# A change to a kernel

A Trainium2 kernel in raw Bass. Each change is traced through the code before it is run; then its result is given, and at the end why.

## The inputs

From the reference program:

~~~python
D_MODEL = 1024
BATCH = 1
SEQ = 512
DEPTH = 2
DEC_BATCH = 8
DEC_SEQ = 8
PAST_LEN = 4096
PAGE_SIZE = 128
N_META = 16
RET_HEADS = 4
RET_DK = 256
RET_DV = 512
RET_QK = RET_HEADS * RET_DK
RET_V = RET_HEADS * RET_DV
CHUNK = 128
ROPE_BASE = 10000.0
LRU_WIDTH = 1536
LRU_BLOCKS = 16
LRU_BLOCK = LRU_WIDTH // LRU_BLOCKS
CONV_W = 4
LRU_C = 8.0
EPS = 1e-6
SPLIT_IDX = (RET_QK,
             2 * RET_QK,
             2 * RET_QK + RET_V,
             2 * RET_QK + 2 * RET_V,
             2 * RET_QK + 2 * RET_V + LRU_WIDTH,
             2 * RET_QK + 2 * RET_V + 2 * LRU_WIDTH,
             2 * RET_QK + 2 * RET_V + 2 * LRU_WIDTH + D_MODEL)
IN_COLS = 2 * RET_QK + 2 * RET_V + 2 * LRU_WIDTH + 2 * D_MODEL
kernel_name = "hybrid_retention_rglru_meta_step"
_drawn_inputs = setup_inputs
def setup_inputs(seed: int = 0) -> dict:
    key = jax.random.key(seed)
    ks = jax.random.split(key, 24)
    f32 = jnp.float32
    a0 = jax.random.uniform(ks[12], (DEPTH, LRU_WIDTH), f32, 0.9, 0.999)
    return {
        "x_prompt": jax.random.normal(ks[0], (BATCH, SEQ, D_MODEL), f32),
        "x_sample": jax.random.normal(ks[1], (DEC_BATCH, DEC_SEQ, D_MODEL), f32),
        "state_ret": 0.3 * jax.random.normal(ks[2], (DEPTH, DEC_BATCH, RET_HEADS, RET_DK, RET_DV), f32),
        "state_conv": jax.random.normal(ks[3], (DEPTH, DEC_BATCH, CONV_W - 1, LRU_WIDTH), f32),
        "state_rglru": 0.5 * jax.random.normal(ks[4], (DEPTH, DEC_BATCH, LRU_WIDTH), f32),
        "meta_tokens": jax.random.normal(ks[5], (N_META, D_MODEL), f32),
        "ln_gain": 1.0 + 0.02 * jax.random.normal(ks[6], (DEPTH, D_MODEL), f32),
        "w_in": jax.random.normal(ks[7], (DEPTH, D_MODEL, IN_COLS), f32) * D_MODEL ** -0.5,
        "conv_w": jax.random.normal(ks[8], (DEPTH, CONV_W, LRU_WIDTH), f32) * CONV_W ** -0.5,
        "conv_b": 0.01 * jax.random.normal(ks[9], (DEPTH, LRU_WIDTH), f32),
        "w_r": jax.random.normal(ks[10], (DEPTH, LRU_BLOCKS, LRU_BLOCK, LRU_BLOCK), f32) * LRU_BLOCK ** -0.5,
        "b_r": 0.01 * jax.random.normal(ks[11], (DEPTH, LRU_WIDTH), f32),
        "w_i": jax.random.normal(ks[13], (DEPTH, LRU_BLOCKS, LRU_BLOCK, LRU_BLOCK), f32) * LRU_BLOCK ** -0.5,
        "b_i": 0.01 * jax.random.normal(ks[14], (DEPTH, LRU_WIDTH), f32),
        "lru_lambda": jnp.log(a0) - jnp.log1p(-a0),
        "gn_gain": 1.0 + 0.02 * jax.random.normal(ks[15], (DEPTH, RET_V), f32),
        "w_a": jax.random.normal(ks[16], (DEPTH, RET_V, D_MODEL), f32) * RET_V ** -0.5,
        "w_b": jax.random.normal(ks[17], (DEPTH, LRU_WIDTH, D_MODEL), f32) * LRU_WIDTH ** -0.5,
        "w_o": jax.random.normal(ks[18], (DEPTH, D_MODEL, D_MODEL), f32) * D_MODEL ** -0.5,
        "final_gain": 1.0 + 0.02 * jax.random.normal(ks[19], (D_MODEL,), f32),
    }
def setup_inputs(seed=0):
    import zlib
    import numpy as np
    out = dict(_drawn_inputs(seed))
    spreads = {}
    factors = {'b_r': 23.056, 'b_i': 8.0, 'gn_gain': 6.314, 'final_gain': 8.029}
    for name, (base, spread) in spreads.items():
        noise = np.random.default_rng([zlib.crc32(name.encode()), seed]).standard_normal(out[name].shape)
        drawn = base * np.exp(spread * noise) if base else spread * noise
        out[name] = __import__('jax').numpy.asarray(drawn.astype(out[name].dtype))
    for name, factor in factors.items():
        out[name] = (out[name] * factor).astype(out[name].dtype)
    return out
~~~

## The kernel

This version passes the check below. Parts that the changes do not touch are left out, as marked.

~~~python
import concourse.bass as bass
from concourse import mybir
from contextlib import ExitStack
import numpy as np
D_MODEL, DEPTH, SEQ, N_META = 1024, 2, 512, 16
DEC_BATCH, DEC_SEQ, PAST_LEN = 8, 8, 4096
HEADS, DK, DV = 4, 256, 512
LRU, LRU_BLOCK, CONV_W, LRU_C = 1536, 96, 4, 8.0
EPS, ROPE_BASE = 1e-6, 10000.0
P = 128
TP = N_META + SEQ
TS = DEC_BATCH * DEC_SEQ
# ... lines 13 to 22 left out
RING = 4
# ... lines 24 to 92 left out
        decay[h] = np.where(x >= 0, np.exp(log_g[h] * np.maximum(x, 0)), 0) * scale
        d = r[None, :] - r[:, None]
        ok = (d >= 0) & (seq[None, :] == seq[:, None])
        c[:TAIL, C_D4 + h * TAIL:C_D4 + (h + 1) * TAIL] = np.where(ok, np.exp(log_g[h] * np.maximum(d, 0)), 0) * scale
        for j in range(4):
            c[:, C_KD + h * TB + j] = np.exp(log_g[h] * (TP - 1 - P * j - p)) * scale
        c[:TAILP, C_KD + h * TB + 4] = np.exp(log_g[h] * (TAILP - 1 - r[:TAILP])) * scale
        c[TAILP:TAIL, C_KD + h * TB + 4] = np.exp(log_g[h] * (DEC_SEQ - 1 - (r[TAILP:] - TAILP) % DEC_SEQ)) * scale
        c[:, C_GQ + h * DEC_SEQ:C_GQ + (h + 1) * DEC_SEQ] = np.exp(log_g[h] * (np.arange(DEC_SEQ) + 1))
        decay[h][:, LATE:] = np.exp(log_g[h] * (np.arange(LATE, TP) - (TP - 1)))
        c[:, C_G8 + h] = np.exp(log_g[h] * DEC_SEQ)
    c[:, C_ID:C_ID + P] = np.eye(P)
    decay[HEADS] = decay[0]
    return c, decay
class Phase:
    def __init__(self, before, passes, units, jobs):
        ring = [name for name, _ in jobs if name[0] != "apart"]
        self.passes, self.units, self.count = passes, units, len(ring)
        self.job0, self.unit0, self.full0 = before
        self.index, self.ends, self.nth = {name: n for n, name in enumerate(ring)}, {}, {}
        full = done = 0
        for name, ends in jobs:
            self.ends[name] = ends
            if ends:
                done += ends
            else:
                full += 1
            self.nth[name] = done if ends else full
        self.full = full
        assert done == units and len(ring) % RING == 0 and units % RING == 0
        self.after = (self.job0 + passes * len(ring), self.unit0 + passes * units, self.full0 + passes * full)
def halves(name, ends):
    return [((name, 0), 0), ((name, 1), ends)]
def phases():
    r = []
    for t in range(4):
        r += halves(("proj", t), 1)
    r += [(("apart", u), 1) for u in range(3)] + [(("v", j), j // 3) for j in range(4)]
    for t in range(8, 11):
        slot = [(("grown", t - 8, i), 0) for i in range(2)]
        if t == 8:
            r += halves(("proj", t), 1) + slot
        elif t == 9:
            r += [((("proj", t), 0), 0)] + slot + [((("proj", t), 1), 1)]
        else:
            r += [((("proj", t), 0), 0)]
        if t == 9:
            r += [(("score", n), 0) for n in range(len(SCORE_JOBS))]
    r += [(("inner", j), 0) for j in range(4)] + [((("proj", 10), 1), 1)]
    r += [(("oT", c), 0) for c in range(4)] + [((("proj", 11), 0), 0), (("oT", 4), 0), ((("proj", 11), 1), 1)]
    for m in range(0, 8, 2):
        r += [((("wa", m + i), n), n * i) for n in range(2) for i in range(2)]
    l = []
    for g in range(2):
        def apart(which):
            return [(("apart", g, which, gate, n), 0) for gate in range(2) for n in range(2)]
        for t in range(5):
            l += halves(("proj", g, t), 1)
        l += apart(0) + halves(("proj", g, 5), 1) + apart(1)
        for gate in range(2):
            l += halves(("gate", g, 3, gate), 0)
        l += apart(2)
    four = [x for t in range(4) for x in halves(("proj", t), 1)]
    b = []
    for m in range(8):
        b += halves(("wb", m), (12 * (m + 1)) // 8 - (12 * m) // 8)
    out = {}
    at = (0, 0, 0)
    for name, passes, units, jobs in (("R", HEADS, 16, r), ("L", 2, 12, l), ("GA", 2, 4, four), ("B", 1, 12, b),
                                      ("O", 2, 4, four)):
        out[name] = Phase(at, passes, units, jobs)
        at = out[name].after
    return out, at
PH, (JOBS_LAYER, UNITS_LAYER, FULL_LAYER) = phases()
UNITS = DEPTH * UNITS_LAYER
B_AT = PH["B"].unit0
TILE_PAIRS = KT // 2
PRODUCTS = 7
PART_UNITS = TILE_PAIRS * PRODUCTS
PART_RING = 2 * RING
# ... lines 173 to 184 stand in the diff
    return (part_place(n) + RING * l) % PART_RING
def stored(u):
    l, at = divmod(u, UNITS_LAYER)
    return l * STORED_LAYER + (at if at < B_AT else at + KT)
assert PART_UNITS % PART_RING == RING and UNITS_LAYER % RING == 0 and B_AT % RING == 0
def trunk(nc, x_in, w_units, gate_w, packs, final_gain, consts, decay, state_ret,
          y_out, ret_p, ret_s, conv_out, h_out):
    f32, f32r = mybir.dt.float32, mybir.dt.float32r
    ALU, ACT = mybir.AluOpType, mybir.ActivationFunctionType
    MUL, ADD, SUB = ALU.mult, ALU.add, ALU.subtract
    ds = bass.ds
    ctx = ExitStack()
    with ctx:
        top = [nc.sbuf_base]
        def keep(name, shape, dt=f32):
            at = (top[0] + 31) // 32 * 32
            top[0] = at + int(np.prod(shape[1:])) * 4
            return nc.alloc_sbuf_tensor_at(name, shape, dt, offset=at)
        def alias(name, of_offset, shape, dt=f32):
            return nc.alloc_sbuf_tensor_at(name, shape, dt, offset=of_offset)
        xn_hi, xn_lo = keep("xn_hi", [P, KT, T], f32r), keep("xn_lo", [P, KT, T], f32r)
        w_hi = keep("w_hi", [P, RING, 1024], f32r)
        top[0] = (top[0] + 31) // 32 * 32
        w_raw = alias("w_raw", top[0], [P, RING, 1024])
        w_lo = keep("w_lo", [P, RING, 1024], f32r)
        acc = keep("acc", [P, KT, T])
        cst = keep("cst", [P, C_W])
        dec = keep("dec", [P, TP])
        lp = keep("lp", [P, L_W])
        fgain = keep("fgain", [P, KT])
        gn_half = keep("gn_half", [P, HEADS * 4])
        lam_c, lam_nc = keep("lam_c", [P, LT]), keep("lam_nc", [P, LT])
        tiny = keep("tiny", [P, 6, LT])
        conv_new = keep("conv_new", [P, LT, SEQS, 3])
        h_new = keep("h_new", [P, LT, SEQS])
        minus_half = keep("minus_half", [P, 8])
        eps = minus_half[:, TB:TB + 1]
        h_first = keep("h_first", [P, DEC_BATCH])
        spare = keep("spare", [P, 8])
        ones = keep("ones", [P, P])
        region = (top[0] + 31) // 32 * 32
        def place(plan, start):
            at, out = start, {}
            for name, shape, dt in plan:
                at = (at + 31) // 32 * 32
                out[name] = (at, nc.alloc_sbuf_tensor_at(name, shape, dt, offset=at))
                at += int(np.prod(shape[1:])) * 4
            assert at <= nc.sbuf_usable_end, (at, nc.sbuf_usable_end)
            return out
        R = place([("qk", [P, 4, T], f32), ("qk_hi", [P, 4, T], f32r), ("vo", [P, TB * 512], f32),
                   ("vtok_lo", [P, TB, DV], f32r), ("vtok_hi", [P, TB, DV], f32r),
                   ("ktok", [P, TB, DK], f32), ("ktok_hi", [P, TB, DK], f32r),
                   ("kst", [P, 2, DK], f32r), ("vst", [P, 2, DV], f32r), ("kst3", [P, DK], f32r),
                   ("sc", [P, SC_W], f32), ("sc_hi", [P, SC_W], f32r),
                   ("qt", [P, 2, 2 * P], f32), ("qt_hi", [P, 2, 2 * P], f32r), ("qx", [P, 2, QUAD], f32),
                   ("stats", [P, TB, 6], f32), ("mv", [P, TB, 2], f32),
                   ("rstd_gn", [P, TB], f32),
                   ("zz", [P, 4, T], f32), ("qz", [P, 2, DEC_BATCH * QUAD], f32), ("S", [P, S_RING, 2, DV], f32)], region)
        qk, vo, vtok_lo, vtok_hi, ktok, ktok_hi, kst, vst, kst3, sc, sc_hi, zz, qz, S = (
            R[n][1] for n in ("qk", "vo", "vtok_lo", "vtok_hi", "ktok", "ktok_hi", "kst", "vst", "kst3",
                              "sc", "sc_hi", "zz", "qz", "S"))
        assert R["qk_hi"][0] == R["qk"][0] + 4 * T * 4
        qk_lohi = alias("qk_lohi", R["qk"][0], [P, 2, 4, T], f32r)
        qk_lo, qk_hi = qk_lohi[:, 0, :, :], qk_lohi[:, 1, :, :]
        ktok_lo = alias("ktok_lo", R["ktok"][0], [P, TB, DK], f32r)
        sc_lo = alias("sc_lo", R["sc"][0], [P, SC_W], f32r)
        oa = alias("oa", R["qk"][0], [P, 4, T])
        oa_lo = alias("oa_lo", R["qk"][0], [P, 4, T], f32r)
        oa_hi = alias("oa_hi", R["qk_hi"][0], [P, 4, T], f32r)
        rot = alias("rot", R["zz"][0], [P, 2, T])
        so_far = []
        for stage, n in enumerate(("qk", "qk_hi")):
            so_far.append((alias(f"sofar_hi{stage}", R[n][0], [P, 2, DV], f32r),
                           alias(f"sofar_lo{stage}", R[n][0] + 2 * DV * 4, [P, 2, DV], f32r)))
        s512 = alias("s512", R["qk"][0], [P, 2, DV])
        tails = alias("tails", R["ktok"][0], [P, DV])
        assert 4 * DV <= 4 * T
        Sp = alias("Sp", R["sc"][0], [P, 2, DV])
        assert 2 * DV <= 2 * SC_W
        qt, qt_hi, qx = R["qt"][1], R["qt_hi"][1], R["qx"][1]
# ... lines 265 to 268 left out
        Lr = place([("ob", [P, LT, T], f32), ("xpad", [P, 3, XPAD], f32), ("ct", [P, 624], f32),
# ... lines 270 to 280 left out
        Mr = place([("ob_hi", [P, LT, T], f32r), ("xT", [P, KT, T], f32)], Lr["xpad"][0])
# ... lines 282 to 292 left out
        Nr = place([("sq", [P, 2, T], f32), ("sqs", [P, KT // 2, T], f32)], region)
        sq, sqs = (Nr[n][1] for n in ("sq", "sqs"))
        assert region + (2 + KT // 2) * T * 4 <= R["vo"][0]
        Xr = place([("xg_hi", [P, KT, T], f32r), ("xg_lo", [P, KT, T], f32r)], R["vo"][0])
# ... lines 297 to 311 left out
        pair = [ctx.enter_context(nc.psum_tensor(f"bank{i}", [P, 2 * 512], f32)) for i in range(RING // 2)]
        pair += [ctx.enter_context(nc.psum_tensor(n, [P, 2 * 512], f32)) for n in ("sums", "last")]
        bank = [pair[i // 2][:, i % 2 * 512:i % 2 * 512 + 512] for i in range(RING)]
# ... lines 315 to 322 left out
        unit_in = [sem(f"unit_in{i}") for i in range(RING)]
        unit_hi, unit_lo, unit_done = sem("unit_hi"), sem("unit_lo"), sem("unit_done")
        psum_full = sem("psum_full")
        bank_free = [sem(f"bank_free{i}") for i in range(RING)]
# ... lines 327 to 367 left out
        part_in = [sem(f"part_in{i}") for i in range(PART_RING)]
        s1_in, s3_in = [sem("s1_in0"), sem("s1_in1")], [sem("s3_in0"), sem("s3_in1")]
        part_sum, part_hi, part_lo, part_done = sem("part_sum"), sem("part_hi"), sem("part_lo"), sem("part_done")
# ... lines 371 to 383 left out
        def psum_of(ph, name):
            return bank[PH[ph].index[name] % RING]
        def freed(ph, name):
            return bank_free[PH[ph].index[name] % RING]
        def wait_bank(eng, ph, l, it, name):
            p = PH[ph]
            n = p.index[name]
            eng.wait_ge(bank_free[n % RING], l * (JOBS_LAYER // RING) + it * (p.count // RING)
                        + ((p.job0 + n) // RING + 1))
# ... lines 393 to 398 left out
            return sum(each[:n]) + sum(1 for j in range(k + 1) if j % GROUP[n])
        def is_value(u):
            at = u % UNITS_LAYER
            return at < HEADS * 16 and 4 <= at % 16 < 8
        def arrived(u):
            return 16 * sum(2 if is_value(n) else 1 for n in range(u + 1) if slot(n) == slot(u))
        def unit_of(ph, l, it, i):
            p = PH[ph]
            return l * UNITS_LAYER + it * p.units + p.unit0 + i
        def part_arrived(l, n):
            return 16 * sum(1 for m in range(l + 1) for k in range(PART_UNITS)
                            if (m < l or part_place(k) <= part_place(n)) and part_slot(m, k) == part_slot(l, n))
        def part_of(tile, l, n):
            at = part_slot(l, n)
            return tile[:, at // 2, at % 2 * 4 * P:at % 2 * 4 * P + 4 * P]
        def v_bank(j):
            return psum_of("R", ("v", j)) if j < 4 else v_last
        def split_hi(act, ph, l, it, i):
            u = unit_of(ph, l, it, i + AHEAD)
            if u >= UNITS:
                return
            act.wait_ge(unit_in[slot(u)], arrived(u))
            act.activation(w_hi[:, slot(u), :], w_raw[:, slot(u), :], ACT.Copy).then_inc(unit_hi, 1)
        def split_lo(dve, ph, l, it, i):
            u = unit_of(ph, l, it, i + AHEAD)
            if u >= UNITS:
                return
            dve.wait_ge(unit_hi, u + 1)
            dve.tensor_tensor(w_lo[:, slot(u), :], w_raw[:, slot(u), :], w_hi[:, slot(u), :].bitcast(f32),
                              SUB).then_inc(unit_lo, 1)
        block = ctx.enter_context(nc.Block())
        @block.sync
        def _(sp):
            def load_x(n):
                a, b = LOADS[n]
                sp.dma_start(acc[:, a:b, :].rearrange("p k t -> p (k t)"), x_in[:, a * T:b * T])\
                    .then_inc(x_init[n], 16)
            def load_unit(i):
                sp.dma_start(w_raw[:, i, :], w_units[i]).then_inc(unit_in[i], 16)
            load_x(0)
            sp.dma_start(w_raw[:, 0, 0:4 * P], w_units[0][:, 0:4 * P]).then_inc(first_in, 16)
            load_x(1)
            load_x(2)
            sp.dma_start(w_raw[:, 0, 4 * P:8 * P], w_units[0][:, 4 * P:8 * P]).then_inc(unit_in[0], 16)
            load_x(3)
            load_unit(1)
            load_x(4)
            sp.dma_start(cst[:, 0:C_D4], consts[:, 0:C_D4]).then_inc(trig_in, 16)
            load_unit(2)
            sp.dma_start(cst[:, C_D4:C_W], consts[:, C_D4:C_W]).then_inc(const_in, 16)
            load_unit(3)
            sp.dma_start(fgain[:, :], final_gain).then_inc(const_in, 16)
            sp.wait_ge(zero_ready, 1)
            sp.dma_start(k_scr[:, 3], kst3[0:TAIL, :].bitcast(f32)).then_inc(scr_in, 16)
            for n in range(2):
                sp.dma_start(v_scr[:, 3, :, n * DK:n * DK + DK], kst3[0:TAIL, :].bitcast(f32)).then_inc(vscr_in, 16)
            def key_rows(hh):
                sp.wait_ge(ktok_ready, hh + 1)
                if hh:
                    sp.wait_ge(st_in, hh * 64)
                for n, src in enumerate((ktok_hi, ktok_lo, ktok_hi)):
                    sp.dma_start(k_scr[:, n], src[0:TAIL, 4, :].bitcast(f32)).then_inc(scr_in, 16)
            def key_stack(hh):
                if hh % HEADS == 0:
                    sp.wait_ge(zero_ready, hh // HEADS + 1)
                sp.wait_ge(scr_in, 16 + hh * 48 + 48)
                sp.dma_start(kst[:, :, :].bitcast(f32), stacked(k_scr)).then_inc(st_in, 16)
                sp.dma_start(kst3[0:STACK * TAILP, :].bitcast(f32), k_scr[0:2].rearrange("s p r e -> (s p r) e"))\
                    .then_inc(st_in, 16)
            def value_rows(hh):
                sp.wait_ge(vth_ready, hh * TB + 1)
                for n in range(2):
                    sp.dma_start(v_scr[:, n], vtok_hi[0:TAIL, 4, :].bitcast(f32)).then_inc(vscr_in, 16)
                sp.wait_ge(v_tail_ready, hh + 1)
                sp.dma_start(v_scr[:, 2], vtok_lo[0:TAIL, 4, :].bitcast(f32)).then_inc(vscr_in, 16)
            def value_stack(hh):
                sp.wait_ge(vscr_in, 32 + hh * 48 + 48)
                sp.dma_start(vst[:, :, :].bitcast(f32), stacked(v_scr)).then_inc(st_in, 16)
                sp.dma_start(vst3[0:STACK * TAILP, :].bitcast(f32), v_scr[0:2].rearrange("s p r e -> (s p r) e"))\
                    .then_inc(st_in, 16)
# ... lines 479 to 490 stand in the diff
            for u in range(RING, UNITS):
                l, at = u // UNITS_LAYER, u % UNITS_LAYER
# ... lines 493 to 499 stand in the diff
                    n = at % 16 - 4
                    for i in range(2):
                        k = 2 * n + i
                        sp.dma_start(w_raw[:, slot(u), i * DV:i * DV + DV].rearrange("p (c w) -> p c w", c=4),
                                     w_units[stored(u) - n:stored(u) - n + 4, :, k * P:k * P + P]
                                     .rearrange("c p w -> p c w")).then_inc(unit_in[slot(u)], 16)
                else:
                    sp.dma_start(w_raw[:, slot(u), :], w_units[stored(u)]).then_inc(unit_in[slot(u)], 16)
                if at < HEADS * 16:
                    hh = l * HEADS + at // 16
                    if at % 16 == 9:
                        key_rows(hh)
                    elif at % 16 == 10:
                        value_rows(hh)
                        key_stack(hh)
                        value_stack(hh)
            for n, (a, b) in enumerate(cut(DEPTH - 1)):
                for k in range(0, KT, 2):
                    sp.wait_ge(y_ready, n * (KT // 2) + k // 2 + 1)
                    sp.dma_start(y_out.rearrange("p (k t) -> p k t", k=KT)[:, k:k + 2, a:b], yT[:, k:k + 2, a:b])\
                        .then_inc(y_stored, 16)
            sp.wait_ge(y_stored, 16 * KT)
        @block.gpsimd
        def _(pool):
            pool.memset(eps[:, :], EPS)
            pool.memset(minus_half[:, 0:TB], -0.5)
            pool.drain().then_inc(eps_ready, 1)
            pool.wait_ge(x_init[len(LOADS) - 1], 16)
            pool.dma_start(lp[:, KT:L_W], packs[0][:, KT:L_W]).then_inc(lp_in, 16)
            pool.dma_start(dec[:, :], decay[0]).then_inc(dec_in, 16)
            def power(tiles, rows, n):
                pool.wait_ge(var_ready, n)
                pool.tensor_tensor(rstd_gn[0:rows, tiles], mv[0:rows, tiles, 1], minus_half[0:rows, tiles],
                                   ALU.pow).then_inc(rsd_ready, 1)
            for l in range(0, DEPTH):
                if l >= 1:
                    pool.wait_ge(x_ready, l * KT)
                pool.memset(qx[:, :, :], 0.0).then_inc(qz_clear, 1)
                pool.memset(qz[:, :, :], 0.0).then_inc(qz_clear, 1)
                pool.memset(kst3[:, :].bitcast(f32), 0.0)
                pool.drain().then_inc(zero_ready, 1)
                if l == 0:
                    pool.wait_ge(std_ready, 2)
                for h in range(0, HEADS):
                    hh = l * HEADS + h
                    def uses(slot):
                        return len(range(slot, DEC_BATCH, S_RING))
                    def load_state(n):
                        s, b = n % S_RING, ORDER[n]
                        src = state_ret[ds(l, 1), b, ds(h, 1), :].rearrange("l h (c p) e -> p (l h c) e", c=2)
                        pool.dma_start(S[:, s, :, :], src).then_inc(s_in[s], 16)
                    def store_state(n):
                        s, b = n % S_RING, ORDER[n]
                        dst = ret_s[ds(l, 1), b, ds(h, 1), :].rearrange("l h (c p) e -> p (l h c) e", c=2)
                        pool.dma_start(dst, S[:, s, :, :]).then_inc(s_out[s], 16)
                    for n in range(S_RING):
                        load_state(n)
                    if h == 0:
                        for k in range(KT):
                            pool.wait_ge(xnh_ready, l * KT + k + 1)
                            apart(pool)
                            pool.tensor_tensor(xn_lo[:, k, :], xnf[:, k % 2, :], xn_hi[:, k, :].bitcast(f32), SUB)\
                                .then_inc(xn_ready, 1)
                        pool.drain()
                    pool.wait_ge(ktok_ready, hh + 1)
                    pool.memset(vst3[STACK * TAILP:P, :].bitcast(f32), 0.0)
                    pool.drain().then_inc(rest_ready, 1)
                    for pair in range(S_RING // PAIRED):
                        pool.wait_ge(s_upd, hh * (DEC_BATCH // PAIRED) + (pair + 1))
                        apart(pool)
                        for n in range(pair * PAIRED, pair * PAIRED + PAIRED):
                            store_state(n)
                        for n in range(pair * PAIRED, pair * PAIRED + PAIRED):
                            pool.wait_ge(s_out[n], (hh * uses(n) + 1) * 16)
                            apart(pool)
                            load_state(n + S_RING)
                    power(slice(0, 4), P, hh * 2 + 1)
                    power(slice(4, 5), P, hh * 2 + 2)
                    pool.wait_ge(on_ready, hh * 2 + 2)
                    for k in range(3):
# ... lines 580 to 608 left out
                def mixes(g):
                    gg = l * GROUPS + g
                    pool.wait_ge(gw_free, l * 6 + g + 2)
                    for tiles_done, parts in ((2, ((0, 0, 96, 128), (0, 1, 0, 96), (1, 1, 64, 128))), (3, ((1, 2, 0, 64),))):
                        for which, ready in enumerate((xch_ready, xcl_ready)):
# ... lines 614 to 635 left out
                for two in range(TILE_PAIRS):
                    for part, (m, k), landed in ((S1, (1, 1), s1_in), (S3, (0, 0), s3_in)):
                        n = two * PRODUCTS + part
                        pool.wait_ge(part_in[part_slot(l, n)], part_arrived(l, n))
                        pool.dma_start(part_of(w_raw, l, n), w_units[l * STORED_LAYER + B_AT + 2 * two + m]
# ... lines 641 to 657 left out
        def _(act):
# ... lines 659 to 705 left out
            for l in range(0, DEPTH):
# ... lines 707 to 711 left out
                for h in range(0, HEADS):
# ... lines 713 to 789 left out
                    for k, piece in enumerate(pieces(l)):
# ... lines 791 to 808 left out
                def xb(it, g, t):
# ... lines 810 to 816 left out
                    for n, (a, b) in enumerate(HALVES):
# ... lines 818 to 838 left out
                def tanh_zl(it, g, t):
# ... lines 840 to 846 left out
                    for n, (a, b) in enumerate(cut(l)):
# ... lines 848 to 851 left out
                def gates(it, g, which):
                    for gate, (dst, bias) in enumerate(((rr, L_BR), (ii, L_BI))):
                        if which == 3:
                            name = (("gate", g, 3, gate), 1)
                            both = pair[PH["L"].index[name] % RING // 2]
# ... lines 857 to 928 left out
                def part_high(two, part):
                    n = two * PRODUCTS + part
                    if part == S1:
                        act.wait_ge(s1_in[two % 2], 16 * (l * (TILE_PAIRS // 2) + two // 2 + 1))
                    elif part == S3:
                        act.wait_ge(s3_in[two % 2], 16 * (l * (TILE_PAIRS // 2) + two // 2 + 1))
                    elif part in (S2, S4):
                        act.wait_ge(part_sum, (l * TILE_PAIRS + two) * 2 + (1 if part == S2 else 2))
# ... lines 937 to 944 left out
                def keep_sum(two, product, ps, to, ready):
                    act.wait_ge(part_done, l * PART_UNITS + two * PRODUCTS + product + 1)
# ... lines 947 to 957 left out
                part_high(0, A11)
                part_high(0, S1)
# ... lines 960 to 963 left out
                part_high(0, S2)
                part_high(0, A12)
# ... lines 966 to 969 left out
                for two in range(TILE_PAIRS):
                    x, more = bank[two % 2], two + 1 < TILE_PAIRS
                    keep_sum(two, A11, x, 0, snap1_ready)
                    keep_sum(two, S1, bank[2], 1, snap5_ready)
                    part_high(two, S3)
                    keep_sum(two, S2, x, 2, snapu_ready)
                    part_high(two, S4)
                    part_high(two, A22)
# ... lines 978 to 980 left out
                    if more:
                        part_high(two + 1, A11)
# ... lines 983 to 987 left out
                    if more:
                        part_high(two + 1, S1)
# ... lines 990 to 992 left out
                    if more:
                        part_high(two + 1, S2)
                        part_high(two + 1, A12)
# ... lines 996 to 999 left out
                    act.wait_ge(part_done, l * PART_UNITS + two * PRODUCTS + A22 + 1)
# ... lines 1001 to 1032 left out
            for n, (a, b) in enumerate(cut(DEPTH - 1)):
# ... lines 1034 to 1042 left out
        def _(dve):
# ... lines 1044 to 1049 left out
            for i in range(RING):
# ... lines 1051 to 1068 left out
            for n, (a, b) in enumerate(LOADS):
# ... lines 1070 to 1086 left out
            for l in range(0, DEPTH):
# ... lines 1088 to 1113 left out
                for h in range(0, HEADS):
# ... lines 1115 to 1155 left out
                    for i in range(11):
                        turn = rot_k if h == 0 and i == 3 else rot
                        if i < 4:
                            at = i // 2 * 2
                            for n, (a, b) in enumerate(cut(l) if i < 2 else HALVES):
# ... lines 1161 to 1246 left out
                        if i == 7:
                            for n, j in enumerate(VALUE_ORDER[1:]):
# ... lines 1249 to 1370 left out
                    for two in range(KT // 2):
                        for n, (a, b) in enumerate(cut(l)):
# ... lines 1373 to 1433 left out
                def silu(it, g, t):
                    gg = l * GROUPS + it * 2 + g
                    for n, (a, b) in enumerate(cut(l)):
# ... lines 1437 to 1532 left out
                def part_low(two, part):
                    n = two * PRODUCTS + part
                    dve.wait_ge(part_hi, l * PART_UNITS + n + 1)
                    dve.tensor_tensor(part_of(w_lo, l, n), part_of(w_raw, l, n), part_of(w_hi, l, n).bitcast(f32),
                                      SUB).then_inc(part_lo, 1)
                def part_add(two, part, other):
                    n, m = two * PRODUCTS + part, two * PRODUCTS + other
                    dve.wait_ge(part_in[part_slot(l, n)], part_arrived(l, n))
                    if other == S1:
# ... lines 1542 to 1545 left out
                def both_sums(two, product, ps, kept, ready, to, tile, a, b):
                    dve.wait_ge(part_done, l * PART_UNITS + two * PRODUCTS + product + 1)
# ... lines 1548 to 1569 left out
                part_low(0, A11)
                part_add(0, S2, S1)
                part_low(0, S1)
                right_low(2, mix2_lo[:, :, 0:wide], of_right(mix2), mix2_hi[:, :, 0:wide])
                part_add(0, S4, S2)
                part_low(0, S2)
                part_low(0, A12)
                right_low(3, edge_lo[:, :, 0:wide], of_right(edge), edge_hi[:, :, 0:wide])
                for two in range(TILE_PAIRS):
# ... lines 1579 to 1583 left out
                    part_low(two, S3)
                    part_low(two, S4)
                    both_sums(two, A12, bank[3], 0, snap1_ready, c11_ready, 2 * two, a0, b0)
                    part_low(two, A22)
                    both_sums(two, S3, x, 1, snap5_ready, c22_ready, 2 * two + 1, a1, b1)
                    if more:
                        part_low(two + 1, A11)
                    else:
                        split_lo(dve, "B", l, 0, 0 - AHEAD)
                    both_sums(two, S4, bank[2], 2, snapu_ready, c12_ready, 2 * two, a1, b1)
                    if more:
                        part_add(two + 1, S2, S1)
                        part_low(two + 1, S1)
                        part_add(two + 1, S4, S2)
                        part_low(two + 1, S2)
                        part_low(two + 1, A12)
# ... lines 1600 to 1615 left out
                for m in range(KT):
                    for n, (a, b) in enumerate(cut(l)):
# ... lines 1618 to 1690 left out
        def _(pe):
# ... lines 1692 to 1714 left out
            def project_first(ph, l, it, ready, first=0, left=None, sums_at=None, behind=3, parted=False):
                x_hi, x_lo = left or (xn_hi, xn_lo)
                columns = cut(l)
                for step in range(KT + behind):
                    if step == sums_at:
                        square_sums(l)
                    for i, k in ((first, step), (first + 1, step - behind)):
# ... lines 1722 to 1727 left out
                        for n, (a, b) in enumerate(columns):
# ... lines 1729 to 1759 left out
            for l in range(0, DEPTH):
                for h in range(0, HEADS):
# ... lines 1762 to 1850 left out
                    for n, parts in enumerate(SCORE_JOBS):
# ... lines 1852 to 1881 left out
                    def inner(i):
                        name = ("inner", i)
                        wait_bank(pe, "R", l, h, name)
                        for n, (j, at) in enumerate(INNER[i]):
# ... lines 1886 to 1940 left out
                    for two in range(KT // 2):
                        i = 12 + two
                        wait_unit("R", l, h, i)
                        for n, (a, b) in enumerate(cut(l)):
# ... lines 1945 to 1959 left out
                def gates(it, g, which):
# ... lines 1961 to 1964 left out
                    for gate in range(2):
# ... lines 1966 to 1970 left out
                        for n, (a, b) in enumerate(HALVES):
# ... lines 1972 to 1996 left out
                def product(two, part, ps, x_hi, x_lo, start):
                    n = two * PRODUCTS + part
                    pe.wait_ge(part_lo, l * PART_UNITS + n + 1)
# ... lines 2000 to 2007 left out
                    ins.then_inc(part_done, 1)
# ... lines 2009 to 2013 left out
                for two in range(TILE_PAIRS):
# ... lines 2015 to 2020 left out
                    product(two, A11, x, xn_hi[:, 0:4, a0:b0], xn_lo[:, 0:4, a0:b0], True)
# ... lines 2022 to 2026 left out
                    product(two, S1, y, diff_hi[:, :, 0:wide], diff_lo[:, :, 0:wide], True)
# ... lines 2028 to 2030 left out
                    product(two, S2, x, mix2_hi[:, :, 0:wide], mix2_lo[:, :, 0:wide], False)
# ... lines 2032 to 2035 left out
                    product(two, A12, z, xn_hi[:, 4:KT, a0:b0], xn_lo[:, 4:KT, a0:b0], True)
# ... lines 2037 to 2039 left out
                    product(two, S3, x, edge_hi[:, :, 0:wide], edge_lo[:, :, 0:wide], False)
                    pe.wait_ge(snap5_ready, pairs + 1)
                    product(two, S4, y, xn_hi[:, 4:KT, a1:b1], xn_lo[:, 4:KT, a1:b1], False)
# ... lines 2043 to 2045 left out
                    product(two, A22, x, xn_hi[:, 0:4, a1:b1], xn_lo[:, 0:4, a1:b1], False)
# ... lines 2047 to 2109 left out
def gate_blocks(w_r, w_i):
    out = np.zeros((DEPTH, GROUPS, P, 2, len(PAIRS), P), w_r.dtype)
    for gate, w in enumerate((w_r, w_i)):
        for l in range(DEPTH):
            for g in range(GROUPS):
# ... lines 2115 to 2117 left out
                for q, (o, k) in enumerate(PAIRS):
# ... lines 2119 to 2132 left out
    for at, name in ((L_CB, "conv_b"), (L_BR, "b_r"), (L_BI, "b_i"), (L_LAM, "lru_lambda")):
# ... lines 2134 to 2167 left out
~~~

## The check

Each version is built for the chip and then run in the instruction-level simulator with its race detector on. The run must end, and the outputs must be finite and agree with the reference within bounds. A version can fail by a data race, a semaphore race, a deadlock, NaN or inf, wrong values, a read of memory that it has not written, or a refusal by the build. The simulator fills memory that was never written with NaN and refuses most reads of bytes that still belong to an earlier tile.

## Change 1, to the kernel above

~~~diff
--- before.py
+++ after.py
@@ -173,12 +173,13 @@
 STORED_LAYER = UNITS_LAYER + KT
 A11, S1, S2, A12, S3, S4, A22 = range(PRODUCTS)
 PART_FROM = ((0, 0), (1, 0), (0, 0), (0, 1), (1, 0), (0, 1), (1, 1))
-LOAD_ORDER = (A11, S1, S2, S3, A12, S4, A22)
+LOAD_ORDER = (A11, S1, S2, S3, S4, A12, A22)
 OB_HIGH = ((0, 1, 2), (3, 4, 5), (6, 7, 8), (9,))
 OB_LOW = ((), (0, 1, 2, 3), (4, 5, 6), (7, 8, 9))
 def slot(u):
     l, at = divmod(u, UNITS_LAYER)
     return (at + PART_RING // 4 * ((l + (at >= B_AT)) % 2)) % RING
+PART_AT = [n // PRODUCTS * PRODUCTS + LOAD_ORDER[n % PRODUCTS] for n in range(PART_UNITS)]
 def part_place(n):
     return n // PRODUCTS * PRODUCTS + LOAD_ORDER.index(n % PRODUCTS)
 def part_slot(l, n):
@@ -479,12 +480,11 @@
             def stacked(scr):
                 return scr[2:10].rearrange("(g q) p r e -> (q p r) g e", g=2)
             def load_parts(l):
-                taken_by = [n // PRODUCTS * PRODUCTS + LOAD_ORDER[n % PRODUCTS] for n in range(PART_UNITS)]
-                for place, n in enumerate(taken_by):
+                for place, n in enumerate(PART_AT):
                     if place < PART_RING:
                         sp.wait_ge(unit_done, l * UNITS_LAYER + B_AT - RING + place // 2 + 1)
                     else:
-                        sp.wait_ge(part_done, l * PART_UNITS + taken_by[place - PART_RING] + 1)
+                        sp.wait_ge(part_done, l * PART_UNITS + PART_AT[place - PART_RING] + 1)
                     m, k = PART_FROM[n % PRODUCTS]
                     sp.dma_start(part_of(w_raw, l, n), w_units[l * STORED_LAYER + B_AT + n // PRODUCTS * 2 + m]
                                  [:, k * 4 * P:k * 4 * P + 4 * P]).then_inc(part_in[part_slot(l, n)], 16)
@@ -493,7 +493,8 @@
                 if at == B_AT:
                     load_parts(l)
                 if B_AT <= at < B_AT + RING:
-                    sp.wait_ge(part_done, l * PART_UNITS + PART_UNITS - 2 * (B_AT + RING - at) + 2)
+                    place = PART_UNITS - 2 * (B_AT + RING - at)
+                    sp.wait_ge(part_done, l * PART_UNITS + max(PART_AT[place:place + 2]) + 1)
                 else:
                     sp.wait_ge(unit_done, u + 1 - RING)
                 if is_value(u):
~~~

### Trace

1. The diff, hunk by hunk.
   - `LOAD_ORDER` swaps the load places of A12 and S4. It feeds `part_place`, hence `part_slot`, `part_arrived`, `part_of` (halves of w_raw, w_hi, w_lo) and the index into `part_in`.
   - `PART_AT` is a new module list.
   - `load_parts` uses `PART_AT` in place of the local `taken_by`.
   - The refill wait for the first four "B" units becomes `max(PART_AT[place:place + 2]) + 1` on `part_done`.

2. Is the permutation inverted correctly, now that it is not its own inverse? Products are A11=0, S1=1, S2=2, A12=3, S3=4, S4=5, A22=6. `LOAD_ORDER` is (0,1,2,4,5,3,6). `PART_AT[3..5]` = 4,5,3, and `part_place` gives A12 place 5, S3 place 3, S4 place 4. Place to product uses indexing and product to place uses `.index`, so the two are true inverses.

3. Names. `PART_AT` follows `PRODUCTS`, `PART_UNITS` and `LOAD_ORDER`. The new `place` in the sync body is local to that body; the helper `place(plan, start)` is called in `trunk`, outside it, and `load_parts` has its own loop variable. Nothing is shadowed at a call.

4. First eight loads, places 0 to 7. The wait is `unit_done` at B_AT - 4 + place//2 + 1. For l=0, places 4 and 5 (S4, A12) lie in unit slot 2, whose last unit is B_AT - 2; the wait is B_AT - 1, its completion. For l=1 both formulas shift by two unit slots. Swapping A12 and S4 leaves them within the same slot.

5. Later loads, tile t, place 7t+q, displace place 7t+q-8.
   - q=0: A11 waits A22 of t-2.
   - q=1,2,3: S1, S2, S3 wait A11, S1, S2 of t-1.
   - q=4: S4 waits S3 of t-1. For t=1, place 12 displaces place 3, which would be nine back; 12-8=4, so the displaced place is 4, in tile 0.

6. Step 5 is off by one there: 7t+q-8 = 7(t-1)+(q-1), so t=1, q=4 is place 11, and it displaces place 3, S3 (n=4), waiting for 5. Place 12 is A12, displacing S4 (n=5), waiting for 6. Place 13 is A22, displacing A12 (n=3), waiting for 4. Each wait is on the real occupant of the half-slot.

7. Could an occupant still be read after its product? `part_add(two, S2, S1)` reads S1 before `part_low(S1)`, and `part_add(S4, S2)` precedes `part_low(S2)`. The products wait for `part_lo`, so `part_done` covers those reads. S3, S4 and A12 are split before their own products.

8. Does the later A12 load close a cycle? A12 of t+1 needs S4 of t. ScalarE has issued `part_high(two, S4)` and `keep_sum` S1 and S2 before `part_high(two + 1, A12)`. VectorE has passed `part_low(two, S4)` and even `both_sums(two, S4, ...)` before `part_low(two + 1, A12)`. The printed PE wait before S4 is `snap5_ready`, from the earlier `keep_sum` S1. No arrow returns to the A12 load. S4 itself loads earlier, after S3 of t.

9. Pool waits `part_in` for S1, then S3, with their places 1 and 3 unchanged. Each half-slot has its own semaphore, and the next DMA there follows the occupant's product, so only one increment is in flight. The Trainium skill's DMA page warns that two DMAs in flight on one semaphore make an intermediate count meaningless; that does not arise.

10. `part_arrived` counts places up to its own. For l=0, A12 of tile 1 has place 12, slot 4, occupied by place 4 then 12: value 32. Consistent with the second load.

11. Last refill, places 20 to 27, tile 3 starting at n=21. Pair 20,21: A22 of tile 2 (20) and A11 (21), wait 22. Pair 22,23: wait 24. Pair 24,25: S3 (25), S4 (26), wait 27. Pair 26,27: A12 (24), A22 (27), wait 28. The old constant would have given 26 for the third pair, before S4 finished; the max covers it. Slots: at=B_AT, l=0 gives unit slot 2, half-slots 4,5 = 20%8, 21%8.

12. Can the wait for 27 stall S4? The one printed "B" split before VectorE's `both_sums` S4 is unit 0, which needs only 22. ScalarE's work for S4 precedes its tail. The other tail splits are in left-out lines, but on both engines S4's needs precede them.

13. The riskiest access is the third "B" unit overwriting S4's half-slot; `max(...)` = 26, plus 1, closes it. No fault was found, so the forecast is a pass.

Verdict before the run: it passes the check (chance of passing: 92 in 100).

### Result

The version passed the check. It also gave the right result on a Trainium2 chip.

## Why change 1 passed

A near version failed with a data race:

~~~text
RaceCondition: Single-core race (core 0)
WRITE(w_raw_52) without proper synchronization with prior op READ(w_lo_53) which is PE instruction #5424, but this WRITE is only synchronized with PE instructions through #5422. The current op is SDMA packets on HWDGE queue of SP (qSPDynamicHW) engines 0,1,2,3,4,5,6,7,8,9,10,11,12,13,14,15 (#194 on engine 0).
Prior Instruction I-15082 :  PE Matmult out=[dt.float32@bank1_set:[[1024, 128], [1, 296]]] in=[dt.float32r@xn_hi_49_set+2664:[[4736, 128], [1, 296]], dt.float32r@w_lo_53_set+512:[[4096, 128], [1, 128]]] start_tensor_calc=False stop_tensor_calc=False tile_size=(128, 128) tile_position=(0, 0) 
[cut]
~~~

From that version to this one:

~~~diff
--- before.py
+++ after.py
@@ -180,4 +180,5 @@
     l, at = divmod(u, UNITS_LAYER)
     return (at + PART_RING // 4 * ((l + (at >= B_AT)) % 2)) % RING
+PART_AT = [n // PRODUCTS * PRODUCTS + LOAD_ORDER[n % PRODUCTS] for n in range(PART_UNITS)]
 def part_place(n):
     return n // PRODUCTS * PRODUCTS + LOAD_ORDER.index(n % PRODUCTS)
@@ -480,10 +481,9 @@
                 return scr[2:10].rearrange("(g q) p r e -> (q p r) g e", g=2)
             def load_parts(l):
-                taken_by = [n // PRODUCTS * PRODUCTS + LOAD_ORDER[n % PRODUCTS] for n in range(PART_UNITS)]
-                for place, n in enumerate(taken_by):
+                for place, n in enumerate(PART_AT):
                     if place < PART_RING:
                         sp.wait_ge(unit_done, l * UNITS_LAYER + B_AT - RING + place // 2 + 1)
                     else:
-                        sp.wait_ge(part_done, l * PART_UNITS + taken_by[place - PART_RING] + 1)
+                        sp.wait_ge(part_done, l * PART_UNITS + PART_AT[place - PART_RING] + 1)
                     m, k = PART_FROM[n % PRODUCTS]
                     sp.dma_start(part_of(w_raw, l, n), w_units[l * STORED_LAYER + B_AT + n // PRODUCTS * 2 + m]
@@ -494,5 +494,6 @@
                     load_parts(l)
                 if B_AT <= at < B_AT + RING:
-                    sp.wait_ge(part_done, l * PART_UNITS + PART_UNITS - 2 * (B_AT + RING - at) + 2)
+                    place = PART_UNITS - 2 * (B_AT + RING - at)
+                    sp.wait_ge(part_done, l * PART_UNITS + max(PART_AT[place:place + 2]) + 1)
                 else:
                     sp.wait_ge(unit_done, u + 1 - RING)
~~~

`LOAD_ORDER` puts S4 at place 4 and A12 at place 5 of a tile, so in tile 3 places 24 and 25 hold S3 (n=25) and S4 (n=26). These two half-slots form the unit slot that the third "B" unit overwrites. Its DMA must therefore wait for 27 on `part_done`; A12 at 26 and A22 at 27 make the fourth pair need 28.

`max(PART_AT[place:place + 2]) + 1` gives 22, 24, 27, 28. The near version's `PART_UNITS - 2 * (B_AT + RING - at) + 2` gives 22, 24, 26, 28, so the third refill could start when S3 was done and S4 was not.

The message fits the pair. The PE read takes `xn_hi` at +2664 = 4·592 + 296, the `xn_hi[:, 4:KT, a1:b1]` operand of S4, and `w_lo` at +512. In layer 0, place 25 gives half-slot 25 % 8 = 1, which starts at element 512; the third unit's slot there is 0. `w_raw` and `w_lo` share bytes. The DMA is synchronized through #5422 and the read is #5424.

The deciding rule comes from the code: `part_done` counts products in the order they are issued, and a place number no longer bounds that order. The other differing lines only rename `taken_by`.

The trace in hindsight. Step 11 decided it: waits of 22, 24, 27, 28, with "The old constant would have given 26", which is exactly the near version's race. Step 13 names the same access as the riskiest.

Step 5 is false in "For t=1, place 12 displaces place 3": q=4 of tile 1 is place 11, which displaces place 3, and place 12 displaces place 4. Step 6 corrects this, and the rest of its counts hold on recounting.

Step 12 rests partly on left-out lines for the tail splits, and step 8 leaves some PE and ScalarE lines unseen. The pass settles the doubt about a deadlock in the simulator, and the run on the chip also gave the right result.

To carry over. When a load order changes, check each wait that turns a load place into a count of finished work: for a slot shared by two parts the count must cover the later-issued of the two, not the later-loaded.
